# A change to a kernel

A Trainium2 kernel in Tile. Each change is traced through the code before it is run; then its result is given, and at the end why.

## The inputs

From the reference program:

~~~python
D_MODEL = 1024
BATCH = 1
SEQ = 256
DEPTH = 4
N_MIXERS = 3
N_GDN = (DEPTH + 2) // 3
N_SB = (DEPTH + 1) // 3
N_DSA = DEPTH // 3
D_FF = 2816
NORM_EPS = 1e-6
ROPE_THETA = 500000.0
Q_BLOCK = 128
GDN_HEADS = 8
GDN_HEAD_DIM = 128
GDN_DIM = GDN_HEADS * GDN_HEAD_DIM
GDN_CONV = 4
GDN_CHUNK = 64
GDN_IN = 4 * GDN_DIM + 2 * GDN_HEADS
SB_HEADS = 8
SB_HEAD_DIM = 128
SB_DIM = SB_HEADS * SB_HEAD_DIM
DSA_HEADS = 8
DSA_Q_RANK = 384
DSA_KV_RANK = 256
DSA_ROPE_DIM = 32
DSA_NOPE_DIM = 96
DSA_QK_DIM = DSA_ROPE_DIM + DSA_NOPE_DIM
DSA_V_DIM = 128
DSA_IDX_HEADS = 8
DSA_IDX_DIM = 64
DSA_TOPK_MAX = 256
DSA_IN = DSA_Q_RANK + DSA_KV_RANK + DSA_ROPE_DIM + DSA_IDX_DIM + DSA_IDX_HEADS
DEPTH_2 = 2
GRID_W = 64
CTX_LEN = 256
N_SUB = 3
NA_HEADS = 8
NA_HEAD_DIM = 64
NA_KH = 8
NA_KW = 16
ML_HEADS = 4
ML_HEAD_DIM = 128
ML_CHUNK = 128
ROPE_THETA_2 = 10000.0
SG_CHUNK = 128
SG_WIDTH = 2048
SG_GROUPS = 8
NA_WIDTH = NA_HEADS * NA_HEAD_DIM
ML_WIDTH = ML_HEADS * ML_HEAD_DIM
def setup_inputs(seed=0):
    out = dict(first_inputs(seed))
    for name, value in second_inputs(seed + 1).items():
        if name != "x":
            out[name + "_2"] = value
    return out
def setup_inputs(seed=0):
    import zlib
    import numpy as np
    out = dict(_drawn_inputs(seed))
    spreads = {}
    factors = {'dsa_cq_norm': 3.309,
     'dsa_ckv_norm': 8.0,
     'dsa_kidx_norm': 3.391,
     'na_rpb_2': 47.613,
     'ml_head_g_2': 8.0,
     'sg_ln_g_2': 8.0,
     'sg_ln_b_2': 40.959,
     'sg_b_s_2': 3.888}
    for name, (base, spread) in spreads.items():
        noise = np.random.default_rng([zlib.crc32(name.encode()), seed]).standard_normal(out[name].shape)
        drawn = base * np.exp(spread * noise) if base else spread * noise
        out[name] = jnp.asarray(drawn.astype(out[name].dtype))
    for name, factor in factors.items():
        out[name] = (out[name] * factor).astype(out[name].dtype)
    return out
~~~

## The kernel

This version passes the check below. Parts that the changes do not touch are left out, as marked.

~~~python
import math
from contextlib import ExitStack, contextmanager
import numpy as np
import concourse.bacc as bacc
import concourse.bass as bass
import concourse.tile as tile
from concourse import bass_utils, mybir
F32 = mybir.dt.float32
F32R = mybir.dt.float32r
AF = mybir.ActivationFunctionType
ALU = mybir.AluOpType
AX = mybir.AxisListType
PSUM = bass.MemoryType.PSUM
D = 1024
NT = 2
FF = 2816
# ... lines 17 to 22 stand in the diff
    out = []
    for cols in groups:
        width = sum(w for _, w in cols)
        nk = min(2 * (1024 // width), rows // 128)
        out.append([(k0, min(nk, rows // 128 - k0), cols)
                    for k0 in range(0, rows // 128, nk)])
    return out
def weave(main, other, every):
    n = 0
    for _ in main:
        n += 1
        if n % every == 0:
            next(other, None)
    for _ in other:
        pass
def staged(n, *stages):
    for step in range(n + len(stages) - 1):
        for s in reversed(range(len(stages))):
            if stages[s] and 0 <= step - s < n:
                stages[s](step - s)
        yield
def skewed(n, *stages):
    for _ in staged(n, *stages):
        pass
def window_bias(rpb):
    rows, width, kw = 4, 64, 16
    cols = np.arange(width)
    first = np.clip(cols - kw // 2, 0, width - kw)
    out = np.full((8, rows, width, rows, width), NEG, rpb.dtype)
    for i in range(rows):
        for a in range(rows):
            for q in range(width):
                ks = first[q] + np.arange(kw)
                out[:, i, q, a, ks] = rpb[:, a - i + 7, ks - q + kw - 1]
    return out.reshape(8, NT, 128, 256).transpose(1, 2, 0, 3)
class Weights:
    def __init__(self, net, name, array, groups):
# ... lines 60 to 64 left out
        self.first = []
        for g in self.groups:
            self.first.append(i)
# ... lines 68 to 77 left out
class Lead:
    def __init__(self, net, gain=None, mod=None, last=None, acc=True):
        self.net, self.gain, self.mod, self.last, self.acc = net, gain, mod, last, acc
        self.x, self.src, self.xts = [None] * NT, [None] * NT, [None] * NT
    def chain(self, t, x):
        net = self.net
        if self.last is not None:
# ... lines 85 to 88 left out
    def flip(self, t):
        if self.xts[t] is None and (self.mod or self.gain is not None):
# ... lines 91 to 94 left out
            self.xts[t] = self.net.transposed(self.src[t], 8, self.gain, shift, acc=self.acc)
# ... lines 96 to 102 left out
class Net:
# ... lines 104 to 113 left out
    def input(self, name, array):
        array = np.ascontiguousarray(array)
        self.arrays[name] = array
        return self.nc.dram_tensor(name, array.shape, mybir.dt.from_np(array.dtype),
                                   kind="ExternalInput").ap()
    def start(self, tc, ctx):
# ... lines 120 to 123 left out
        self.rawp = pool("raw", 3)
        self.hip = pool("whi", 4)
# ... lines 126 to 129 left out
        self.sp = pool("small", 27)
        self.gp = pool("gates", 2)
        self.mp = pool("modacc", 2)
        self.acc = pool("acc", 4, space=PSUM)
# ... lines 134 to 138 left out
        tables = {
            "ident": part == free,
            "ones": np.ones((128, 128)),
            "le": part <= free,
            "lt": part < free,
            "gt": part > free,
            "ge": part >= free,
# ... lines 146 to 162 left out
        self.later = lambda: load("tables", [k for k in tables if k != "ident"])
# ... lines 164 to 168 left out
    def t4(self, shape, name="a", dtype=F32):
        return self.p4.tile(shape, dtype, name=self.uid(name), tag="s4")
# ... lines 171 to 178 left out
    def bank(self, shape=(128, 512), name="p"):
        return self.ps.tile(list(shape), F32, name=self.uid(name), tag="ps")
    def uid(self, s):
        self.n += 1
        return f"{s}_{self.n}"
    def wload(self, w, g, u0=0, u1=None):
        nc = self.nc
        out = []
        for j, (k0, nk, cols) in list(enumerate(w.groups[g]))[u0:u1]:
            width = sum(c for _, c in cols)
            n = nk * width
            raw = self.rawp.tile([128, 2048], F32, name=self.uid("raw"), tag="raw")
            step = -(-nk // 2)
# ... lines 192 to 205 left out
                    hi = self.hip.tile([128, kn, width], F32R, name=self.uid("wh"), tag="wh")
# ... lines 207 to 214 left out
        t.matmul(out, xh, wh, start=start, stop=False)
        t.matmul(out, xh, wl, start=False, stop=False)
        t.matmul(out, xl, wh, start=False, stop=stop)
    def mmk(self, outs, xts, units, c0, c1, first=True, last=True, by_tile=False):
# ... lines 219 to 243 left out
    def split(self, hi, lo, src):
        self.nc.scalar.activation(hi, src, AF.Copy)
        self.nc.vector.tensor_sub(lo, src, hi)
# ... lines 247 to 253 left out
    def transposed(self, x, nk, gain=None, shift=None, name="xt", into=None, acc=False):
        nc = self.nc
        hi, lo = into or self.parts(nk, name)
        for k0 in range(0, nk, 4):
# ... lines 258 to 265 left out
            if gain is not None and shift is not None:
                full = self.t2([128, 4, 128], "xg")
            for k in range(kn):
                if gain is None:
                    b = shift[:, k0 + k:k0 + k + 1]
                    nc.scalar.activation(hi[:, k0 + k], pt[:, k], AF.Identity, bias=b)
                    nc.vector.scalar_tensor_tensor(lo[:, k0 + k], pt[:, k], b, hi[:, k0 + k],
                                                   op0=ALU.add, op1=ALU.subtract)
                    continue
                g = gain[:, k0 + k:k0 + k + 1]
                if shift is None:
                    nc.scalar.activation(hi[:, k0 + k], pt[:, k], AF.Copy, scale=g)
                    nc.vector.scalar_tensor_tensor(lo[:, k0 + k], pt[:, k], g, hi[:, k0 + k],
                                                   op0=ALU.mult, op1=ALU.subtract)
                else:
                    b = shift[:, k0 + k:k0 + k + 1]
                    nc.scalar.activation(hi[:, k0 + k], pt[:, k], AF.Identity, scale=g, bias=b)
                    nc.vector.tensor_scalar(full[:, k], pt[:, k], g, b, op0=ALU.mult, op1=ALU.add)
                    nc.vector.tensor_sub(lo[:, k0 + k], full[:, k], hi[:, k0 + k])
        return hi, lo
    def ffn(self, lead, wgu, wdn, residual, middle=None):
        nc = self.nc
        nch = 6
        x, xts = lead.finish()
        acc = self.accs()
        hts = {}
        rs = None
        def chunk(c):
            nonlocal rs
            for n in range(self.ticks if c else 0):
                if next(self.background, True) and c == 5:
# ... lines 297 to 306 left out
            if c == 0:
                rs = lead.norms()
            for t in range(NT):
                sg = self.t2([128, width], "sg")
                nc.scalar.activation(sg, pgs[t][:, :width], AF.Silu, scale=1.0 if rs is None else rs[t])
# ... lines 312 to 316 left out
            for t in range(NT):
                pu, sg = pus[t], sgs[t]
                h = self.t2([128, width], "h")
                if rs is None:
                    nc.vector.tensor_mul(h, pu, sg)
                else:
                    nc.vector.scalar_tensor_tensor(h, pu, rs[t], sg, op0=ALU.mult, op1=ALU.mult)
# ... lines 324 to 328 left out
        def down(c, n, units, tiles=range(NT)):
            for j, (_, kn, hi, lo) in enumerate(units):
                for k in range(kn):
                    for t in tiles:
                        hh, hl = hts[c, t]
                        kt = kn * j + k
                        self.mm3(acc[t][n], hh[:, kt], hl[:, kt], hi[:, k], lo[:, k], c == 0 and kt == 0, False)
        def last(units, t, order):
            hh, hl = hts[5, t]
            for n, k in order:
                _, _, hi, lo = units[k]
                s = slice(512 * n, 512 * n + 512)
                self.mm3(acc[t][n], hh[:, k], hl[:, k], hi[:, 0, s], lo[:, 0, s], False, k == 1)
# ... lines 342 to 353 left out
        first = self.wload(wdn, 8) if self.extra else []
        u4, u5 = self.wload(wdn, 9), self.wload(wdn, 10)
        for t in range(NT):
            down(4, 0, first, [t])
# ... lines 358 to 361 left out
            self.lead.chain(t, residual(x[t], acc[t], t))
    def accs(self):
        return [[self.acc.tile([128, 512], F32, name=self.uid("acc"), tag="acc") for _ in range(2)]
                for _ in range(NT)]
    def half(self, x, acc, t):
        xn = self.t4([128, D], "x")
        for n in range(2):
            s = slice(n * 512, n * 512 + 512)
            self.nc.vector.scalar_tensor_tensor(xn[:, s], acc[n], 0.5, x[:, s],
                                                op0=ALU.mult, op1=ALU.add)
# ... lines 372 to 386 left out
    def load_x(self, name, a):
        ap = self.input(name, a)
        out = []
        for t in range(NT):
            xt = self.t4([128, D], "x")
            self.nc.sync.dma_start(xt, ap[t * 128:(t + 1) * 128])
            out.append(xt)
        return out
    def project(self, w, g, xts, use, tiles=range(NT)):
        units = self.wload(w, g)
        width = sum(c for _, c in w.groups[g][0][2])
        ps = [self.acc.tile([128, width], F32, name=self.uid("pj"), tag="acc") for _ in tiles]
        self.mmk(ps, [xts[t] for t in tiles], units, 0, width, by_tile=self.fresh)
# ... lines 400 to 405 stand in the diff
        acc = self.accs()
        for n in range(2):
            last = len(w.groups[n])
            for u in range(0, last, 2):
                units = [(k0 % 8, *more) for k0, *more in self.wload(w, n, u, u + 2)]
                parts = [xt[u // 2] if isinstance(xt, list) else xt for xt in xts]
                if n == 0 or u + 2 < last:
                    self.mmk([a[n] for a in acc], parts, units, 0, 512, u == 0, u + 2 == last, by_tile)
                    continue
                for t in range(NT):
                    self.mmk([acc[t][n]], [parts[t]], units[:2], 0, 512, u == 0, False)
                    if t:
                        self.lead.flip(0)
                    self.mmk([acc[t][n]], [parts[t]], units[2:], 0, 512, False, True)
                    self.lead.chain(t, residual(lead.x[t], acc[t], t))
    def full(self, x, acc, t):
        xn = self.t4([128, D], "x")
        for n in range(2):
            s = slice(n * 512, n * 512 + 512)
            self.nc.vector.tensor_add(xn[:, s], acc[n], x[:, s])
# ... lines 426 to 429 left out
    def table_of_log_and_exp(self, after):
        if self.log_exp is None and after is not None:
            with self.tc.issue_after(after.ins):
                self.log_exp = self.nc.scalar.preload_act_table_set("natural_log_exp_and_others")
        with self.tc.issue_after(self.log_exp.ins):
            yield
    def stick_breaking(self, lead, w_in, w_out):
        nc = self.nc
        x, xts = lead.finish()
        rs = lead.norms()
        qt, kt, v = [None] * 2, [None] * 2, [None] * NT
        for t in range(NT):
            v[t] = self.t4([128, 8, 128], "v")
        def heads(g, scale):
            dst = self.t4([128, 4, 256], "qk")
            def use(t, p):
                nat = self.t2([128, 512], "nat")
                nc.scalar.activation(nat, p, AF.Copy, scale=rs[t])
                pt = self.bank((128, 4, 128), "pt")
                for h in range(4):
                    nc.tensor.transpose(pt[:, h], nat[:, h * 128:(h + 1) * 128], self.ident)
                nc.vector.tensor_scalar(dst[:, :, t * 128:(t + 1) * 128], pt, scale, None, op0=ALU.mult)
            self.project(w_in, g, xts, use)
# ... lines 453 to 458 left out
        earlier = self.lt[:, None, :].to_broadcast([128, 2, 128])
        def breaks(g, h):
# ... lines 461 to 463 left out
            la, lb, lf = self.t2([128, 384], "la"), self.t2([128, 384], "lb"), self.t2([128, 384], "lf")
            first = nc.scalar.activation(la, z, AF.Abs)
            with self.table_of_log_and_exp(first):
                nc.scalar.activation(la, la, AF.Exp, scale=-1.0)
                nc.scalar.activation(la, la, AF.Ln, bias=1.0)
            nc.vector.scalar_tensor_tensor(lb, z, 0.0, la, op0=ALU.min, op1=ALU.subtract)
            nc.vector.tensor_sub(lf, lb, z)
            nc.vector.tensor_mul(diag(lf), diag(lf), earlier)
            logs[g, h] = lb, lf
        def weights(g, h):
            lb, lf = logs[g, h]
            s = self.bank((128, 384), "sfx")
            nc.tensor.matmul(s[:, :256], self.gt, lf[:, :256], start=True, stop=False)
            nc.tensor.matmul(s[:, 128:256], self.ones, lf[:, 256:], start=False, stop=True)
            nc.tensor.matmul(s[:, 256:], self.gt, lf[:, 256:], start=True, stop=True)
# ... lines 479 to 482 left out
        def attend(g, h):
            o = self.bank((128, 256), "o")
            hs, lb = 4 * g + h, att[g, h]
            nc.tensor.matmul(o, v[0][:, hs, :], lb[:, :256], start=True, stop=False)
            nc.tensor.matmul(o[:, 128:], v[1][:, hs, :], lb[:, 256:], start=False, stop=True)
            for t in range(NT):
                hi, lo = ots[t]
                self.split(hi[:, hs], lo[:, hs], o[:, t * 128:(t + 1) * 128])
        def values(g):
            def use(t, p):
                nc.scalar.activation(v[t][:, 4 * g:4 * g + 4].rearrange("p a b -> p (a b)"), p,
                                     AF.Copy, scale=rs[t])
            self.project(w_in, 4 + g, xts, use)
# ... lines 496 to 500 left out
        for g in range(2):
            values(g)
# ... lines 503 to 505 left out
    def gdn(self, lead, j):
        nc, inp = self.nc, self.inputs
        H = 8
        w_in = Weights(self, f"gdn_in{j}", inp["gdn_w_in"][j],
                       [[(c, 512)] for c in range(0, 4096, 512)] + [[(4096, 16)]])
        w_out = self.halves(f"gdn_out{j}", inp["gdn_w_out"][j])
        conv = self.small_input(f"gdn_conv{j}",
                                inp["gdn_conv"][j].reshape(4, 24, 128).transpose(2, 1, 0))
        rows = self.small_input(f"gdn_rows{j}", np.broadcast_to(np.concatenate(
            [inp["gdn_a_log"][j], inp["gdn_dt_bias"][j], inp["gdn_norm"][j]]), (128, 144)))
        a_log, dt_bias, norm = rows[:, :8], rows[:, 8:16], rows[:, 16:]
        if j == 0:
            nc.scalar.activation(self.identr, self.ident, AF.Copy)
            nc.scalar.activation(self.beforer, self.before, AF.Copy)
# ... lines 520 to 528 stand in the diff
        bt = lambda a: a.rearrange("p (t h) -> p t h", t=NT)
        for t in range(NT):
            nc.vector.tensor_add(ba[:, t, 8:], ba[:, t, 8:], dt_bias)
        la = nc.scalar.activation(bt(ab), ba[:, :, 8:], AF.Abs)
        self.log_exp = None
        with self.table_of_log_and_exp(la):
            nc.scalar.activation(ab, ab, AF.Exp, scale=-1.0)
            nc.scalar.activation(ab, ab, AF.Ln, bias=1.0)
            nc.scalar.activation(bt(beta), ba[:, :, :8], AF.Exp, scale=-1.0)
            nc.scalar.activation(nega, a_log, AF.Exp)
        nc.vector.tensor_scalar(beta, beta, 1.0, None, op0=ALU.add)
        nc.vector.reciprocal(beta, beta)
        nc.vector.scalar_tensor_tensor(bt(sp), ba[:, :, 8:], 0.0, bt(ab), op0=ALU.max, op1=ALU.add)
        for t in range(NT):
            nc.vector.scalar_tensor_tensor(bt(g)[:, t], bt(sp)[:, t], -1.0, nega, op0=ALU.mult, op1=ALU.mult)
        pg = self.bank((128, 16), "pg")
        nc.tensor.matmul(pg[:, :8], self.gt, g[:, :8], start=True, stop=True)
        nc.tensor.matmul(pg[:, 8:], self.le, g[:, 8:], start=True, stop=True)
        e_last = nc.scalar.activation(gs[:, 5], pg, AF.Exp)
        wide = lambda a: a[:, :, None].to_broadcast([128, H, 128])
        flat = lambda a: a.rearrange("p a b -> p (a b)")
        lt_, qm = [], []
        for t in range(NT):
            ht = slice(t * 8, t * 8 + 8)
            gm = self.t4([128, H, 128], "gm")
            nc.vector.tensor_mul(gm, self.le[:, None, :].to_broadcast([128, H, 128]), wide(g[:, ht]))
            qm.append(self.t4([128, H, 128], "dec"))
            lt_.append(self.t4([128, H, 128], "lt"))
            for n in range(2):
                seg = self.bank((128, 4, 128), "seg")
                nc.tensor.matmul(flat(seg), self.gt, flat(gm[:, 4 * n:4 * n + 4]), start=True, stop=False)
                nc.tensor.matmul(flat(seg), self.identr, self.beforer[:, None, :].to_broadcast([128, 4, 128]),
                                 start=False, stop=True)
                e_last = nc.scalar.activation(qm[t][:, 4 * n:4 * n + 4], seg, AF.Exp)
        kq = [[self.t4([128, 4, 2, 128], "kq") for _ in range(2)] for _ in range(NT)]
        def conv_group(g6, table, g2=None, which=0):
            nat = [self.t2([128, 512], "nat") for _ in range(NT)]
            def use(t, p):
                nc.scalar.activation(nat[t], p, AF.Copy, scale=rs[t])
            self.project(w_in, g6, xts, use)
            ys = []
            for pr in range(2):
# ... lines 571 to 576 left out
                for c in range(2):
                    taps = conv[:, 4 * g6 + 2 * pr + c, :]
                    nc.scalar.activation(y[:, c], pt[:, c], AF.Copy, scale=taps[:, 3:4])
                    for s in range(1, 4):
                        nc.vector.scalar_tensor_tensor(y[:, c, s:], pt[:, c, :256 - s], taps[:, 3 - s:4 - s],
                                                       y[:, c, s:], op0=ALU.mult, op1=ALU.add)
                with self.tc.issue_after(table.ins):
                    if g2 is None:
# ... lines 585 to 593 left out
        def squares(g2, which):
            pn = self.bank((128, NT, 4), "pn")
            for t in range(NT):
                sq = self.t2([128, 4, 128], "sq")
                nc.scalar.activation(sq, kq[t][g2][:, :, which, :], AF.Square)
                for c in range(4):
                    nc.tensor.matmul(pn[:, t, c:c + 1], sq[:, c], self.ones[:, :1], start=True, stop=True)
            sc = 128.0 if which else 1.0
            n = nrm[:, which, :, 4 * g2:4 * g2 + 4]
            nc.vector.tensor_scalar(n, pn, sc, sc * EPS, op0=ALU.mult, op1=ALU.add)
            if not which:
                nc.vector.tensor_copy(bt(inv_nk)[:, :, 4 * g2:4 * g2 + 4], n)
            nc.gpsimd.tensor_tensor(n, n, self.mhalf[:, :, None].to_broadcast([128, NT, 4]), op=ALU.pow)
# ... lines 607 to 610 left out
        kd = self.t4([128, H, 128], "kd")
        def products(g2):
# ... lines 613 to 616 left out
            for pr in range(2):
                for t in range(NT):
# ... lines 619 to 622 left out
                    hs = slice(4 * g2 + 2 * pr, 4 * g2 + 2 * pr + 2)
                    for c in range(2):
                        h = hs.start + c
                        nc.vector.scalar_tensor_tensor(lt_[t][:, h], pk[:, c, 0], bt(bnn)[:, t, h:h + 1],
                                                       qm[t][:, h], op0=ALU.mult, op1=ALU.mult)
                    nc.vector.tensor_mul(qm[t][:, hs], pk[:, :, 1], qm[t][:, hs])
# ... lines 629 to 631 left out
            nc.vector.tensor_mul(kd[:, g4], pt, ed[:, g4, None].to_broadcast([128, 4, 128]))
# ... lines 633 to 639 left out
        vn = [self.t4([128, H, 128], "vn") for _ in range(NT)]
        zs = [self.t4([128, H, 128], "z") for _ in range(NT)]
        def rest():
            for g2 in range(2):
                ys = conv_group(4 + g2, e_last)
                yield
                for t in range(NT):
# ... lines 647 to 649 left out
                    nc.vector.tensor_mul(vn[t][:, 4 * g2:4 * g2 + 4], pt, inv_nk[
                        :, 8 * t + 4 * g2:8 * t + 4 * g2 + 4, None].to_broadcast([128, 4, 128]))
                yield
            for g2 in range(2):
                def use(t, p):
                    zt = zs[t][:, 4 * g2:4 * g2 + 4]
                    with self.tc.issue_after(e_last.ins):
                        nc.scalar.activation(flat(zt), p, AF.Silu, scale=rs[t])
                    nc.vector.tensor_mul(zt, zt, norm[:, None, :].to_broadcast([128, 4, 128]))
                self.project(w_in, 6 + g2, xts, use)
                yield
        weave(self.inverses(lt_), rest(), 2)
# ... lines 662 to 716 left out
    def head_rstd(self, o, nh, scale=None, eps=EPS):
# ... lines 718 to 727 left out
        nc.gpsimd.tensor_tensor(ss, ss, self.mhalf.to_broadcast([128, nh]), op=ALU.pow)
        return ss
    def inverses(self, lts):
        nc = self.nc
        H = 8
        quads = [slice(32 * c, 32 * c + 32) for c in range(4)]
        small = lambda name: self.t1([128, H, 32], name)
# ... lines 735 to 813 left out
    def dsa(self, lead):
        nc, inp = self.nc, self.inputs
        H, TOPK = 8, 64
        w_in = Weights(self, "dsa_in", inp["dsa_w_in"][0], [[(384, 360)], [(0, 384)]])
# ... lines 818 to 831 left out
        x, xts = lead.finish()
        rs = lead.norms()
# ... lines 834 to 851 left out
        def keys(t, p):
# ... lines 853 to 858 left out
            raw = self.t1([128, 1, 64], "kir")
# ... lines 860 to 922 left out
        scale = 128 ** -0.5
# ... lines 924 to 931 left out
        def head_queries(g):
            def use(t, p):
                nat, src = self.t2([128, 4, 128], "qn"), self.t1([128, 4, 32], "qs")
                p = p.rearrange("p (a b) -> p a b", a=4)
                nc.scalar.activation(nat, p, AF.Copy, scale=rq[t])
                nc.vector.tensor_copy(src, nat[:, :, :32])
                rotate(nat, src, t, 16, 0)
                flip(nat, qt[g], t, scale)
            self.project(w_uq, g, cqts, use)
        def head_keys(g):
            def use(t, p):
                nat = self.t2([128, 4, 128], "kn")
                nc.scalar.activation(nat[:, :, 32:], p.rearrange("p (a b) -> p a b", a=4), AF.Copy, scale=rkv[t])
                nc.vector.tensor_copy(nat[:, :, :32], krope[:, t, None, :].to_broadcast([128, 4, 32]))
                flip(nat, kt[g], t, 1.0)
            self.project(w_uk, g, ckts, use)
        def head_values(g):
            def use(t, p):
                nc.scalar.activation(v[t][:, 4 * g:4 * g + 4].rearrange("p a b -> p (a b)"), p,
                                     AF.Copy, scale=rkv[t])
# ... lines 952 to 954 left out
        def scores(h):
# ... lines 956 to 1053 left out
    def modulation(self):
# ... lines 1055 to 1059 left out
        for l in range(2):
# ... lines 1061 to 1078 left out
            for term in range(9):
# ... lines 1080 to 1082 left out
                for n in range(2):
                    accs = [self.mp.tile([128, 512], F32, name=self.uid("ma"), tag="ma") for _ in who]
                    for u, (k0, nk, _) in enumerate(w.groups[2 * term + n]):
                        for a in range(0, nk, 2):
                            raw = self.gp.tile([128, 2, 512], F32, name=self.uid("mr"), tag="gate")
# ... lines 1088 to 1109 left out
    def row(self, col, scale=1.0):
# ... lines 1111 to 1126 left out
        for _ in range(n):
            if next(self.filler, True):
                self.quota -= 1
    def context_ffn(self, wgu, wdn):
# ... lines 1131 to 1136 left out
        xts = [(self.tc4([128, 8, 128], F32R), self.tc4([128, 8, 128], F32R)) for _ in range(NT)]
        yield from self.modulated_context([load(t) for t in range(NT)], 0, xts)
# ... lines 1139 to 1144 left out
        for c in range(6):
# ... lines 1146 to 1155 left out
            for t in range(NT):
                nc.vector.tensor_mul(sgs[t], ps[t], sgs[t])
                ht = self.gp.tile([128, 2, width // 128, 128], F32R, name=self.uid("ch"), tag="gate")
                hts.append(self.transposed(sgs[t], width // 128, into=(ht[:, 0], ht[:, 1])))
            yield False
            units = None
            for n in range(2):
                if units is None or c < 5:
                    units = self.wload(wdn, 2 * c + n)
                ps = [self.acc.tile([128, 512], F32, name=self.uid("cd"), tag="acc") for _ in range(NT)]
                s = slice(512 * n, 512 * n + 512)
                for j, (_, kn, hi, lo) in enumerate(units):
# ... lines 1168 to 1174 left out
                for t in range(NT):
                    if c == 0:
                        nc.scalar.activation(out[t][:, s], ps[t], AF.Copy)
                    else:
                        nc.vector.tensor_add(out[t][:, s], ps[t], out[t][:, s])
                yield n == 1
        gate = self.row(self.mods[0, 1][:, 16:24], 0.5)
        xs = [load(t) for t in range(NT)]
        yield False
        for t, x in enumerate(xs):
            nc.vector.tensor_mul(out[t], out[t], gate)
            nc.vector.tensor_add(out[t], out[t], x)
        yield False
        self.context = [(self.tc4([128, 8, 128], F32R), self.tc4([128, 8, 128], F32R)) for _ in range(NT)]
        yield from self.modulated_context(out, 1, self.context)
    def modulated_context(self, x, j, into):
        mod = self.mods[0, 1][:, 24 * j:24 * j + 16]
        xs = []
        for t in range(NT):
            r = self.rstd(x[t], D)
            xs.append(self.t4([128, D], "xs"))
            self.nc.vector.tensor_scalar(xs[t], x[t], r, None, op0=ALU.mult)
        yield False
        for t in range(NT):
            self.transposed(xs[t], 8, mod[:, 8:], mod[:, :8], into=into[t])
    def gated(self, x, acc, t):
        xn = self.t4([128, D], "x")
        for n in range(2):
            s = slice(n * 512, n * 512 + 512)
            self.nc.vector.tensor_mul(xn[:, s], acc[n], self.gate[:, s])
            self.nc.vector.tensor_add(xn[:, s], xn[:, s], x[:, s])
        return xn
    def modulated_ffn(self, lead, l, j):
        first = (l, j) == (0, 0)
        if first:
            self.even = self.even_weights()
            ctx = self.context_gates(*self.even)
        def middle(c):
            if c == 3:
                if first:
                    self.memory = self.context_memory(*ctx)
# ... lines 1216 to 1223 left out
    def spatial_gating(self, lead):
        nc, inp = self.nc, self.inputs
        w_in = self.halves("sg_in", inp["sg_w_in_2"][0])
# ... lines 1227 to 1230 left out
        _, xts = lead.finish()
        ws = self.t4([128, 8, 128], "ws")
        nc.sync.dma_start(ws, self.input("sg_ws", inp["sg_w_s_2"][0].transpose(1, 0, 2)))
        wst = self.t4([128, 8, 128], "wst")
        for n in range(2):
# ... lines 1236 to 1238 left out
            nc.scalar.activation(wst[:, 4 * n:4 * n + 4], pt, AF.Copy)
        uv = [[self.t4([128, 1024], "uv") for _ in range(4)] for _ in range(NT)]
        def activations(g):
            def use(t, p):
                nc.scalar.activation(uv[t][g // 2][:, 512 * (g % 2):512 * (g % 2) + 512], p, AF.Gelu_apprx_tanh)
            self.project(w_in, g, xts, use)
        for g in (4, 5, 6, 7, 0, 1, 2, 3):
            activations(g)
        gain = [self.t4([128, 1024], "lng") for _ in range(2)]
        bias = [self.t4([128, 1024], "lnb") for _ in range(2)]
# ... lines 1249 to 1253 left out
        for t in range(NT):
# ... lines 1255 to 1259 left out
            nc.vector.tensor_scalar(r, mv[:, 1:2], EPS, None, op0=ALU.add)
            nc.gpsimd.tensor_tensor(r, r, self.mhalf, op=ALU.pow)
            for n in range(2):
                v = uv[t][2 + n]
                nc.vector.tensor_scalar(v, v, mv[:, :1], r, op0=ALU.subtract, op1=ALU.mult)
                nc.vector.tensor_mul(v, v, gain[n])
                nc.vector.tensor_add(v, v, bias[n])
                for h in range(2):
# ... lines 1268 to 1272 left out
                    for g in range(2):
                        gg = 4 * n + 2 * h + g
                        u = uv[t][n][:, 512 * h + 256 * g:512 * h + 256 * g + 256]
                        nc.vector.scalar_tensor_tensor(u, pm[:, 256 * g:256 * g + 256], bs[:, gg:gg + 1], u,
                                                       op0=ALU.add, op1=ALU.mult)
                yts[t][n] = self.transposed(uv[t][n], 8, name="yt")
        self.project_out(w_out, yts, lead, self.gated)
    def even_weights(self):
        inp = self.inputs
        w = Weights(self, "mix_in", inp["mix_w_in_2"][0],
                    [[(c, 512)] for c in range(0, 3584, 512)] + [[(3584, 16)]])
        b = self.cols_input("ml_gate_b", np.broadcast_to(inp["ml_gate_b_2"][0].reshape(16), (128, 16)))
        return w, b
    def memory_gates(self, w, b, xts):
# ... lines 1287 to 1295 stand in the diff
            nc.vector.tensor_copy(lf[:, t], pick(1)[:, t])
        first = nc.scalar.activation(la, lf, AF.Abs)
        self.log_exp = None
        with self.table_of_log_and_exp(first):
            nc.scalar.activation(la, la, AF.Exp, scale=-1.0)
            nc.scalar.activation(la, la, AF.Ln, bias=1.0)
        nc.vector.scalar_tensor_tensor(lf, lf, 0.0, la, op0=ALU.min, op1=ALU.subtract)
        return li, lf
    def context_keys(self, w):
        nc = self.nc
# ... lines 1306 to 1312 stand in the diff
        kb, vb = self.tc4([128, NT, 4, 128]), self.tc4([128, NT, 4, 129])
        self.project(w, 4, xts, lambda t, p: nc.scalar.activation(
            kb[:, t].rearrange("p a b -> p (a b)"), p, AF.Copy, scale=128 ** -0.5))
        nc.vector.memset(vb[:, :, :, 128:], 1.0)
        self.project(w, 5, xts, lambda t, p: nc.scalar.activation(
            vb[:, t, :, :128], p.rearrange("p (a b) -> p a b", a=4), AF.Copy))
        return kb, vb, *self.memory_gates(w, b, xts)
    def context_memory(self, kb, vb, li, lf):
# ... lines 1321 to 1323 left out
        m(pw[:, 0, 0], self.gt, lf[:, 0, 0], start=True, stop=False)
        m(pw[:, 0, 0], self.ones, lf[:, 1, 0], start=False, stop=True)
        m(pw[:, 0, 1], self.lt, lf[:, 0, 1], start=True, stop=True)
        m(pw[:, 1, 0], self.gt, lf[:, 1, 0], start=True, stop=True)
        m(pw[:, 1, 1], self.lt, lf[:, 1, 1], start=True, stop=False)
        m(pw[:, 1, 1], self.ones, lf[:, 0, 1], start=False, stop=True)
        wt = self.t1([128, NT, 8], "wt")
        flat = lambda a: a.rearrange("p t d h -> p t (d h)")
        nc.vector.tensor_add(wt, flat(pw), flat(li))
        pm = self.bank((128, 512))
        m(pm[:8, 256:257], flat(lf)[:, 0], self.ones[:, :1], start=True, stop=False)
        m(pm[:8, 256:257], flat(lf)[:, 1], self.ones[:, :1], start=False, stop=True)
        for t in range(NT):
            nc.tensor.transpose(pm[:8, t * 128:(t + 1) * 128], wt[:, t], self.ident)
# ... lines 1338 to 1340 left out
        nc.vector.tensor_scalar(dg[:8], self.ident[:8, :8], mx[:8], None, op0=ALU.mult)
        pb = self.bank((128, 8))
        m(pb, self.ones[:8, :], dg[:8], start=True, stop=True)
        m0 = self.cp.tile([128, 8], F32, name="m0")
        nc.vector.tensor_copy(m0, pb)
        nc.vector.tensor_sub(wt, wt, m0[:, None, :].to_broadcast([128, NT, 8]))
        with self.table_of_log_and_exp(None):
            nc.scalar.activation(wt, wt, AF.Exp)
        mem = [self.t4([128, 4, 129], "mem") for _ in range(2)]
        for d in range(2):
            ka = self.gp.tile([128, NT, 4, 128], F32, name=self.uid("ka"), tag="gate")
            nc.vector.tensor_mul(ka, kb, wt[:, :, 4 * d:4 * d + 4, None].to_broadcast([128, NT, 4, 128]))
            for n in range(2):
                pc = self.bank((128, 2, 129))
                for h in range(2):
                    for t in range(NT):
                        m(pc[:, h], ka[:, t, 2 * n + h], vb[:, t, 2 * n + h], start=t == 0, stop=t == 1)
                nc.scalar.activation(mem[d][:, 2 * n:2 * n + 2], pc, AF.Copy)
        return mem, m0
    def flipped_heads(self, p, dst, t, scale):
        nc = self.nc
        nat = self.t2([128, 512], "nat")
        nc.scalar.activation(nat, p, AF.Copy, scale=scale)
        self.flip4(nat, dst, t)
# ... lines 1365 to 1369 left out
    def even_mixer(self, lead):
        nc, inp = self.nc, self.inputs
        (w, b), (mem, m0) = self.even, self.memory
# ... lines 1373 to 1381 left out
        bias = self.input("na_bias", window_bias(inp["na_rpb_2"][0]))
        _, xts = lead.finish()
        qa, ka = self.t4([128, 4, 256], "qa"), self.t4([128, 4, 256], "ka")
        va = self.t4([128, NT, 512], "va")
        biases = {}
        def load_bias(g):
            for t in range(NT):
# ... lines 1389 to 1404 stand in the diff
            def use(t, p):
                src, nat = self.t2([128, 4, 64, 2], "src"), self.t2([128, 4, 64, 2], "nat")
                tmp = self.t2([128, 2, 4, 64], "rt")
                nc.scalar.activation(src.rearrange("p h c s -> p (h c s)"), p, AF.Copy, scale=scale)
                cos, sin = (rope[:, t, i, None, :].to_broadcast([128, 4, 64]) for i in range(2))
                u, v = src[:, :, :, 0], src[:, :, :, 1]
                nc.vector.tensor_mul(tmp[:, 0], v, sin)
                nc.vector.tensor_mul(tmp[:, 1], u, sin)
                nc.vector.tensor_mul(nat[:, :, :, 0], u, cos)
                nc.vector.tensor_mul(nat[:, :, :, 1], v, cos)
                nc.vector.tensor_sub(nat[:, :, :, 0], nat[:, :, :, 0], tmp[:, 0])
                nc.vector.tensor_add(nat[:, :, :, 1], nat[:, :, :, 1], tmp[:, 1])
# ... lines 1417 to 1445 stand in the diff
            a = self.t2([128, 3, 128], "am")
            tri = self.lt if d else self.gt
            for blk, t in ((0, 0), (2, 1)):
                nc.vector.tensor_scalar(a[:, blk], tri, f(t), None, op0=ALU.mult)
                nc.vector.scalar_tensor_tensor(a[:, blk], self.ident, li[:, t, d, h:h + 1], a[:, blk],
                                               op0=ALU.mult, op1=ALU.add)
            nc.vector.tensor_scalar(a[:, 1], self.ones, f(1 - d), None, op0=ALU.mult)
            wide = lambda b0, b1: a[:, b0:b1].rearrange("p a b -> p (a b)")
            lw = logw[i] = self.bank((128, 384), "lw")
            if d == 0:
                m(lw[:, :128], self.le, a[:, 0], start=True, stop=True)
                m(lw[:, 128:], self.le, wide(1, 3), start=True, stop=False)
                m(lw[:, 128:256], self.ones, a[:, 0], start=False, stop=True)
            else:
                m(lw[:, 256:], self.ge, a[:, 2], start=True, stop=True)
                m(lw[:, :256], self.ge, wide(0, 2), start=True, stop=False)
                m(lw[:, 128:256], self.ones, a[:, 2], start=False, stop=True)
            if d == 0:
                s = self.bank((128, 512), "qk")
                for t in range(NT):
                    m(s[:, 256 * t:256 * t + 256], qb[:, h, 128 * t:128 * t + 128], kb[:, h], start=True, stop=True)
                qk[h] = self.t2([128, 512], "qk")
                nc.scalar.activation(qk[h], s, AF.Copy)
        def weigh(i):
            h, d = divmod(i, 2)
            lw = logw[i]
            dg = lw.rearrange("p (b c) -> p b c", b=3)[:, ::2, :]
            mask = (self.before if d else self.after)[:, None, :].to_broadcast([128, 2, 128])
            nc.vector.tensor_add(dg, dg, mask)
            wl = lin[:, 4 * d + h]
            sm = small[i] = self.ts(12)
# ... lines 1477 to 1480 left out
            nc.vector.tensor_scalar(ex[:, :2], mt, -1.0, None, op0=ALU.mult)
# ... lines 1482 to 1487 left out
            p = prob[i] = self.t2([128, 384], "p")
            for t in range(NT):
# ... lines 1490 to 1492 left out
                nc.vector.scalar_tensor_tensor(p[:, c], qk[h][:, at:at + n], 1.0, wgt[:, c], op0=ALU.mult,
                                               op1=ALU.mult, accum_out=row[:, t:t + 1])
        def flips(i):
            pt = self.bank((128, 3, 128), "pt")
            for k in range(3):
                nc.tensor.transpose(pt[:, k], prob[i][:, 128 * k:128 * k + 128], self.ident)
            prob[i] = self.t2([128, 3, 128], "pT")
            nc.scalar.activation(prob[i], pt, AF.Copy)
        def read(i):
            h, d = divmod(i, 2)
            pn, pi = self.bank((128, NT, 128), "pn"), self.bank((128, NT, 129), "pi")
            for t in range(NT):
                b0, b1 = blocks[d, t]
                for blk in range(b0, b1):
                    s = (0, 0, 1)[blk] if d == 0 else (0, 1, 1)[blk]
                    m(pn[:, t], prob[i][:, blk], vb[:, s, h], start=blk == b0, stop=blk == b1 - 1)
                m(pi[:, t], qb[:, h, 128 * t:128 * t + 128], mem[d][:, h], start=True, stop=True)
            sm = small[i]
            row, em, wi = sm[:, 6:8], sm[:, 8:10], sm[:, 10:12]
            tmp = self.t2([128, NT, 129], "tmp")
            for t in range(NT):
                nc.scalar.activation(tmp[:, t], pi[:, t], AF.Copy, scale=wi[:, t:t + 1])
# ... lines 1515 to 1520 left out
            for t in range(NT):
                if d == 0:
                    nc.vector.tensor_scalar(hs[:, t, h], tmp[:, t, :128], den[:, t:t + 1], None, op0=ALU.mult)
                else:
                    nc.vector.scalar_tensor_tensor(hs[:, t, h], tmp[:, t, :128], den[:, t:t + 1], hs[:, t, h],
                                                   op0=ALU.mult, op1=ALU.add)
        ots = [[], []]
        att, att_t, pair = {}, {}, {}
# ... lines 1529 to 1535 stand in the diff
            s = self.acc.tile([128, 512], F32, name=self.uid("s"), tag="acc")
            kx = self.kvx[0]
            q = qa[half, j, 128 * t:128 * t + 128]
            m(s[:, :256], q, ka[half, j], start=True, stop=True)
            m(s[:, 256:], q, kx[half, j], start=True, stop=True)
            nc.vector.tensor_add(s[:, :256], s[:, :256], biases[h // 4, t][:, h % 4])
            mx, d = self.ts(1), self.ts(1)
# ... lines 1543 to 1547 left out
            nc.vector.tensor_scalar(p, p, d, None, op0=ALU.mult)
        def att_flips(i):
# ... lines 1550 to 1556 left out
            if t:
                nc.scalar.activation(dst, pt, AF.Copy)
            else:
                nc.vector.tensor_copy(dst, pt)
        def att_read(i):
# ... lines 1562 to 1565 left out
            if h % 2 == 0:
                pair["o"] = self.acc.tile([128, 256], F32, name=self.uid("o"), tag="acc")
            o = pair["o"]
            for k in range(4):
                v = (va if k < 2 else self.kvx[1])[:, k % 2, 64 * h:64 * h + 64]
                m(o[half], v, att_t[h][:, k], start=k == 0, stop=k == 3)
            if h % 2:
                for t in range(NT):
                    self.split(ots[0][t][:, 0, j], ots[0][t][:, 1, j], o[:, t * 128:(t + 1) * 128])
        def memory():
            yield from staged(8, log_weights, weigh, flips, read)
            for t in range(NT):
                rn = self.head_rstd(hs[:, t], 4)
                nc.vector.tensor_mul(hs[:, t], hs[:, t], rn[:, :, None].to_broadcast([128, 4, 128]))
                nc.vector.tensor_mul(hs[:, t], hs[:, t], so[:, t].rearrange("p (a b) -> p a b", a=4))
                yield
        def out(u, n, tiles=range(NT), units=None):
            units = units or self.wload(w_out, n, u, u + 1)
# ... lines 1584 to 1600 stand in the diff
            ot = ots[1][t]
            self.transposed(hs[:, t].rearrange("p a b -> p (a b)"), 4, into=(ot[:, 0], ot[:, 1]))
        for t in range(NT):
            out(1, 0, [t], units[0])
            if t:
                self.lead.flip(0)
            out(1, 1, [t], units[1])
            self.lead.chain(t, self.gated(lead.x[t], acc[t], t))
class DownWeights(Weights):
    def __init__(self, net, name, array):
        packed = np.zeros((11, 128, 2048), np.float32)
        self.groups, self.first = [], list(range(11))
# ... lines 1613 to 1620 left out
def launch(inputs, program, out_shapes):
    nc = bacc.Bacc("TRN2", target_bir_lowering=False, num_devices=1)
    net = Net(nc, inputs)
    outs = [nc.dram_tensor(f"out_{i}", s, F32, kind="ExternalOutput").ap()
            for i, s in enumerate(out_shapes)]
    with tile.TileContext(nc) as tc, ExitStack() as ctx:
        net.start(tc, ctx)
        program(net, *outs)
# ... lines 1629 to 1638 left out
~~~

## The check

Each version is built for the chip and then run in the instruction-level simulator with its race detector on. The run must end, and the outputs must be finite and agree with the reference within bounds. A version can fail by a data race, a semaphore race, a deadlock, NaN or inf, wrong values, a read of memory that it has not written, or a refusal by the build. The simulator fills memory that was never written with NaN and refuses most reads of bytes that still belong to an earlier tile. Tile gives a tile its slot at its first write; tiles of one tag take their slots in the order in which the code first writes them, while other ready work may be reordered; a deadlock over slots is found when the kernel is built.

## Change 1, to the kernel above

~~~diff
--- before.py
+++ after.py
@@ -17,6 +17,7 @@
 EPS = 1e-6
 FILL = (1, 1, 1, 2, 4)
 QUOTA = (1, 1, 2, 2)
+ORDER = "mpmpmpmpmpmpaampaaamaamaamaamaaamaamopp"
 TICKS = (5, 5)
 NEG = -1e30
 def units_of(rows, groups):
@@ -400,6 +401,20 @@
         self.fresh = False
         for t, p in zip(tiles, ps):
             use(t, p)
+    def project_gates(self, w, g, xts, use):
+        nc = self.nc
+        raw = self.rawp.tile([128, 2048], F32, name=self.uid("raw"), tag="raw")
+        nc.sync.dma_start(raw[:, :128], w.ap[w.first[g]][:, :128])
+        wt = self.hip.tile([128, 8, 2, 16], F32R, name=self.uid("wh"), tag="wh")
+        self.split(wt[:, :, 0], wt[:, :, 1], raw[:, :128].rearrange("p (k c) -> p k c", k=8))
+        p = self.acc.tile([128, NT, 32], F32, name=self.uid("pj"), tag="acc")
+        for t, (xh, xl) in enumerate(xts):
+            for k in range(8):
+                nc.tensor.matmul(p[:, t], xh[:, k], wt[:, k].rearrange("p a b -> p (a b)"),
+                                 start=k == 0, stop=False)
+                nc.tensor.matmul(p[:, t, :16], xl[:, k], wt[:, k, 0], start=False, stop=k == 7)
+        for t in range(NT):
+            use(t, p[:, t, :16], p[:, t, 16:])
     def project_out(self, w, xts, lead, residual, by_tile=False):
         while self.quota > 0:
             self.fill()
@@ -520,9 +535,10 @@
         x, xts = lead.finish()
         rs = lead.norms()
         ba = self.t1([128, NT, 16], "ba")
-        def gates(t, p):
-            nc.vector.tensor_scalar(ba[:, t], p, rs[t], None, op0=ALU.mult)
-        self.project(w_in, 8, xts, gates)
+        def gates(t, p, rest):
+            nc.scalar.activation(ba[:, t], p, AF.Copy, scale=rs[t])
+            nc.vector.scalar_tensor_tensor(ba[:, t], rest, rs[t], ba[:, t], op0=ALU.mult, op1=ALU.add)
+        self.project_gates(w_in, 8, xts, gates)
         gs = self.t1([128, 8, 16], "gs")
         beta, g, sp, ab = gs[:, 0], gs[:, 1], gs[:, 2], gs[:, 3]
         nega, ed, ec, et = gs[:, 4, :8], gs[:, 5, :8], gs[:, 5, 8:], gs[:, 6, :8]
@@ -1287,9 +1303,10 @@
         nc = self.nc
         g = self.t1([128, NT, 16], "mg")
         li, lf, la = (self.t1([128, NT, 2, 4], n) for n in ("li", "lf", "la"))
-        def use(t, p):
+        def use(t, p, rest):
             nc.vector.tensor_add(g[:, t], p, b)
-        self.project(w, 7, xts, use)
+            nc.vector.tensor_add(g[:, t], rest, g[:, t])
+        self.project_gates(w, 7, xts, use)
         pick = lambda i: g.rearrange("p t (h d s) -> p s t d h", h=4, d=2, s=2)[:, i]
         for t in range(NT):
             nc.vector.tensor_copy(li[:, t], pick(0)[:, t])
@@ -1306,7 +1323,9 @@
         kx, vx = self.kvx = [self.gp.tile(shape, F32, name=self.uid("kvx"), tag="gate")
                              for shape in ([128, 4, 256], [128, NT, 512])]
         self.project(w, 1, self.context, lambda t, p: self.flipped_heads(p, kx, t, 1.0))
+        yield
         self.project(w, 2, self.context, lambda t, p: nc.scalar.activation(vx[:, t], p, AF.Copy))
+        yield
     def context_gates(self, w, b):
         nc = self.nc
         xts = self.context
@@ -1389,16 +1408,10 @@
                 biases[g, t] = self.tc4([128, 4, 256])
                 nc.sync.dma_start(biases[g, t], bias[t, :, 4 * g:4 * g + 4])
         load_bias(0)
-        self.project(w, 0, xts, lambda t, p: self.flipped_heads(p, qa, t, 0.125))
-        self.project(w, 1, xts, lambda t, p: self.flipped_heads(p, ka, t, 1.0))
-        self.context_keys(w)
-        load_bias(1)
         so = self.t4([128, NT, 512], "so")
         def out_gate(t, p):
             nc.scalar.activation(so[:, t], p, AF.Sigmoid)
             nc.vector.tensor_mul(so[:, t], so[:, t], head_g)
-        self.project(w, 6, xts, out_gate)
-        li, lf = self.memory_gates(w, b, xts)
         qb, kb = self.t4([128, 4, 256], "qb"), self.t4([128, 4, 256], "kb")
         vb = self.t4([128, NT, 4, 128], "vb")
         def rotated(dst, scale):
@@ -1417,29 +1430,41 @@
                 self.flip4(nat.rearrange("p h c s -> p (h c s)"), dst, t)
             return use
         lin = self.t1([128, 8, NT], "lin")
-        hs, prob, logw, qk, small = None, {}, {}, {}, {}
+        hs = self.t4([128, NT, 4, 128], "hs")
+        prob, logw, qk, small = {}, {}, {}, {}
         blocks = {(0, 0): (0, 1), (0, 1): (1, 3), (1, 0): (0, 2), (1, 1): (2, 3)}
         cols = lambda d, t: slice(128 * blocks[d, t][0], 128 * blocks[d, t][1])
+        self.project(w, 3, xts, rotated(qb, 1.0))
+        li, lf = self.memory_gates(w, b, xts)
+        self.project(w, 4, xts, rotated(kb, 128 ** -0.5))
+        flat = lambda a: a.rearrange("p t d h -> p t (d h)")
+        pl = self.bank((128, NT, 2, 4))
+        m(pl[:, 0, 0], self.le, lf[:, 0, 0], start=True, stop=True)
+        m(pl[:, 0, 1], self.ge, lf[:, 0, 1], start=True, stop=False)
+        m(pl[:, 0, 1], self.ones, lf[:, 1, 1], start=False, stop=True)
+        m(pl[:, 1, 0], self.le, lf[:, 1, 0], start=True, stop=False)
+        m(pl[:, 1, 0], self.ones, lf[:, 0, 0], start=False, stop=True)
+        m(pl[:, 1, 1], self.ge, lf[:, 1, 1], start=True, stop=True)
+        nc.vector.tensor_add(lin.rearrange("p a t -> p t a"), flat(pl),
+                             m0[:, None, :].to_broadcast([128, NT, 8]))
         def projections():
-            self.project(w, 2, xts, lambda t, p: nc.scalar.activation(va[:, t], p, AF.Copy))
+            self.project(w, 0, xts, lambda t, p: self.flipped_heads(p, qa, t, 0.125))
             yield
-            self.project(w, 3, xts, rotated(qb, 1.0))
-            yield
-            flat = lambda a: a.rearrange("p t d h -> p t (d h)")
-            pl = self.bank((128, NT, 2, 4))
-            m(pl[:, 0, 0], self.le, lf[:, 0, 0], start=True, stop=True)
-            m(pl[:, 0, 1], self.ge, lf[:, 0, 1], start=True, stop=False)
-            m(pl[:, 0, 1], self.ones, lf[:, 1, 1], start=False, stop=True)
-            m(pl[:, 1, 0], self.le, lf[:, 1, 0], start=True, stop=False)
-            m(pl[:, 1, 0], self.ones, lf[:, 0, 0], start=False, stop=True)
-            m(pl[:, 1, 1], self.ge, lf[:, 1, 1], start=True, stop=True)
-            nc.vector.tensor_add(lin.rearrange("p a t -> p t a"), flat(pl),
-                                 m0[:, None, :].to_broadcast([128, NT, 8]))
-            self.project(w, 4, xts, rotated(kb, 128 ** -0.5))
+            self.project(w, 1, xts, lambda t, p: self.flipped_heads(p, ka, t, 1.0))
             yield
             self.project(w, 5, xts, lambda t, p: nc.scalar.activation(
                 vb[:, t].rearrange("p a b -> p (a b)"), p, AF.Copy))
             yield
+            yield from self.context_keys(w)
+            load_bias(1)
+            self.project(w, 2, xts, lambda t, p: nc.scalar.activation(va[:, t], p, AF.Copy))
+            yield
+            self.project(w, 6, xts, out_gate)
+            half_parts(0)
+            yield
+            for n in range(2):
+                out(0, n)
+                yield
         def log_weights(i):
             h, d = divmod(i, 2)
             f = lambda t: lf[:, t, d, h:h + 1]
@@ -1529,7 +1554,6 @@
         def half_parts(n):
             for t in range(NT):
                 ots[n].append(self.t4([128, 2, 4, 128], "ot", F32R))
-        half_parts(0)
         def scores(i):
             h, t = divmod(i, 2)
             half, j = slice(64 * (h % 2), 64 * (h % 2) + 64), h // 2
@@ -1584,17 +1608,18 @@
             parts = [(ots[u][t][:, 0], ots[u][t][:, 1]) for t in tiles]
             self.mmk([acc[t][n] for t in tiles], parts, [(k0 % 4, *more) for k0, *more in units],
                      0, 512, u == 0, u == 1)
-        def outs():
-            for n in range(2):
-                out(0, n)
-                yield
-        later = projections()
-        next(later)
-        weave(staged(16, scores, None, att_flips, att_read), later, 4)
+        turns = {"m": memory(), "a": staged(16, scores, None, att_flips, att_read), "p": projections()}
+        acc = None
+        for step in ORDER:
+            if step == "o":
+                for _ in turns["a"]:
+                    pass
+                acc = self.accs()
+            else:
+                next(turns[step], None)
         self.rows(0, 1)
-        hs = self.t4([128, NT, 4, 128], "hs")
-        acc = self.accs()
-        weave(memory(), outs(), 4)
+        for _ in turns["m"]:
+            pass
         half_parts(1)
         units = [self.wload(w_out, n, 1, 2) for n in range(2)]
         for t in range(NT):
~~~

### Trace

1. Hunks in order.
- `ORDER`: a string of turns, no memory.
- `project_gates`: one `raw` tile (3 slots), one `wh` tile (4 slots), one `acc` PSUM tile `[128, 2, 32]`.
- `gdn` gates and `memory_gates`: `use` takes two PSUM slices; writes `ba` and `g`.
- `context_keys`: becomes a generator of two yields; `kvx` in tag `gate`.
- `even_mixer`: projections 3, gates and 4 come first, `lin` and `pl` move out of the generator, `hs` is named early; projections 0, 1, 5, context keys, 2, 6, `half_parts(0)` and `out(0, n)` form one generator.
- The tail: three generators driven by `ORDER`; `accs()` at "o"; `rows(0, 1)` after it.

2. Arithmetic of `project_gates`. The old `mm3` sums xh·wh + xh·wl + xl·wh. The new code sends `wt[:, k]` as 32 columns: columns 0-15 get xh·wh, 16-31 get xh·wl, and the second matmul adds xl·wh to columns 0-15. `use` receives `p[:, t, :16]` and `p[:, t, 16:]` and adds them. The three terms are all there.
The width is 16, so `min(2 * (1024 // 16), 8)` = 8: one unit of 8·16 = 128 values, which is `raw[:, :128]`. The packing of `Weights` is left out; the view "p (k c)" matches the `[128, kn, width]` order of `wh` in `wload`.

3. PSUM bits. For t=0, k=0, `start=True` on 32 columns clears the bank's bits and sets these 32; the following xl matmul, k=0, with start False accumulates on set bits. At k=7 the last matmul has `stop` on 16 columns only. Does the missing stop on columns 16-31 matter? The Trainium skill's PSUM page says that `last_mm` has no observable effect on hardware. At t=1, `start` clears the t=0 bits, but no t=0 matmul remains and TensorE writes land in issue order. Data stays. The tile takes 256 bytes, inside one bank. Likely closed.

4. Operands. `split` writes `wt` as F32R on ScalarE and VectorE from SBUF, with step 32; both matmul operands are F32R. In `gdn`, ScalarE writes `ba[:, t]` from PSUM, then `scalar_tensor_tensor(ba[:, t], rest, rs[t], ba[:, t], ...)` has one PSUM tensor input: rest·rs + ba. In `memory_gates`, p + b, then rest + g; again one PSUM input each. Tile serializes the two engines on that bank, since both go through the same tile. No write to `g` is missing.
`project_gates` leaves `self.fresh` alone, so the next `project` may run by tile. A 512-wide group has nk=4 twice, step 2, so four `wh` tiles against four slots; the whole group fits.

5. Counts of `ORDER`. "mpmpmpmpmpmp" gives 6 m and 6 p; "aamp" gives 2 a, m7, p7; "aaam" 5 a, m8; "aam" three times gives 11 a, m11; "aaam" 14 a, m12; "aam" 16 a, m13; then "o", p8, p9.
`projections` yields: 1 after group 0, 2 after group 1, 3 after group 5, 4 and 5 inside `context_keys`, 6 after group 2, 7 after group 6 and `half_parts(0)`, 8 and 9 after `out(0, 0)` and `out(0, 1)`. So `out` first runs at p8, after `acc = self.accs()`; the closure sees the list and not None.

6. Is everything written before the memory turns read it? m1 runs `log_weights(0)`: `qb`, `kb`, `li`, `lf` are written before any turn. m2 runs `weigh(0)`, which reads `lin`, written just above. m4 runs `read(0)`, which reads `vb`; three p precede m4 and p3 writes `vb`. `hs` is first written there, with d=0, and d=1 adds in `read(1)` at m5. `staged(8, ...)` of four stages has 11 yields, so m12 and m13 are the head norm for t=0 and t=1, which read `so`, written at p7, before m8. All ordered.

7. Attention turns. The first a follows p6: `qa` (p1), `ka` (p2), `kvx[0]` (p4), `kvx[1]` (p5), `load_bias(1)` and `va` (p6). `load_bias(0)` precedes all. Step 3 is the first `att_read`, the third a being step 2, so it comes after p7 where `half_parts(0)` fills `ots[0]`. Total steps 16+3 = 19; 16 a's, and "o" drains three. p8 then reads complete `ots[0]`. Closed.
Names: `m` is now called in the function body, earlier than before; every function-level line from 1382 on is printed and none defines it, so it stands earlier, in the omitted 1373-1381 as `m0` and `mem` are.

8. Slots of `acc` (4). Projections use 2, p7 comes before any `o`. Between turns at most one `pair["o"]` is open while `scores` takes one `s`. At "o" all are read, so `accs()` can take four. Memory turns use only `bank`. Then `rows(0, 1)` runs with all four `acc` slots held, whereas it used to run before `accs()`. Does it need an `acc` tile? Its lines are left out; nothing printed shows it, so nothing follows.

9. Slots of `ps`. Between memory steps one `logw` bank is open; `read` adds two, `flips` one, `log_weights` two after `weigh` has finished the old bank. The peak is three. `flipped_heads` and attention flips take one that is read at once.

10. Slots of `s4`. The pool size is left out, so old and new peaks are compared, counting `xts` as four either way. Old, when group 5 is projected at attention step 12: x 2, `xts` 4, `qa ka va so qb kb vb` 7, `mem` 2, `ots` 2 = 17. New, at p7: x 2, `xts` 4, the same 7, `hs` 1, `mem` 2 = 16, `ots` not yet written. After p7 `xts` frees four. So the moved `hs` does not raise the peak.
Tag `gate`: `kvx` takes both slots as before. `biases`: the second pair is still written after the last context read.

11. Two-KiB tiles. Memory keeps `qk`, `prob` before and after the flip, 3 across turns; attention may keep 2 more if its weights lie there. These were sequential and now overlap: about 6 or 7 at peak, the pool size being left out. `stick_breaking` also keeps several per head in flight. Small tiles: 12-wide `sm` stays open for two or three i, against 27. No excess is shown.

12. Activation tables. `Sigmoid` at p7 now falls among Exp work, after the explicit preload. Could Exp read a missing entry afterwards? The Trainium skill's ScalarE page says a back-end pass puts a load before every activation that needs one; the `Silu` after `e_last` in `gdn` relies on that too. It costs time only.

13. Weighing. No fault is shown. The riskiest new access is `read(0)` on `vb` at m4, closed by p3 in `ORDER`; next is the accumulation in columns 16-31, closed by the start at k=0. What remains open is slot pressure: the overlap of 2-KiB tiles, and `rows` after `accs()`. A failure there would be a deadlock, but the forecast is a pass.

Verdict before the run: it passes the check (chance of passing: 79 in 100).

### Result

The version passed the check.

## Why change 1 passed

A near version read memory that it had not written, or went out of bounds:

~~~text
RuntimeError: Attempt to read data for sbuf tensor ot_4466_23136 (id: 3601) accessed memory that's potentially conflicting with
  - x_4230_21973 (line 171, 
~~~

From that version to this one:

~~~diff
--- before.py
+++ after.py
@@ -1613,9 +1613,12 @@
         for step in ORDER:
             if step == "o":
+                for _ in turns["a"]:
+                    pass
                 acc = self.accs()
             else:
                 next(turns[step], None)
         self.rows(0, 1)
-        assert all(next(g, None) is None for g in turns.values())
+        for _ in turns["m"]:
+            pass
         half_parts(1)
         units = [self.wload(w_out, n, 1, 2) for n in range(2)]
~~~

The weakest place is the attention generator. `staged(16, scores, None, att_flips, att_read)` makes 16 + 4 - 1 = 19 steps, and `ORDER` holds only sixteen "a" turns. After them `att_read` has run for i = 0 to 12. The missing calls, 13 to 15, cover the end of head 6 and all of head 7. On odd heads `att_read` writes `ots[0][t][:, 0, j]` and `[:, 1, j]`; with `j` likely `h // 2`, as in `scores`, slice 3 of both `ot` tiles would be missing.

At "o" the line `for _ in turns["a"]` with `pass` runs those three steps, then `acc = self.accs()`. Only afterwards do the two last "p" turns call `out(0, n)`, which reads `ots[0]`.

The near version lacks that loop. Its `assert` could not protect: it stands after the "p" turns, and these generators yield None, so `next(g, None) is None` holds while steps remain. Its message names an `ot` tensor whose read touches bytes of an `x` tile; that fits slice 3 unwritten in a reused slot, though the slice itself is likely.

The rule, a tile's bytes must be written before they are read, comes from the check. The earlier kernel was protected by `weave(staged(...), later, 4)`, which ran attention to its end before `outs()`.

On a chip. No chip run of this version is shown, and a pass in the simulator leaves that open.

The trace in hindsight. The forecast was right. Step 7 decided it: "Total steps 16+3 = 19; 16 a's, and "o" drains three", ahead of p8. Recounted: 16 "a", 13 "m" and 9 "p" turns; memory yields 11 + 2 = 13 and `projections` yields 9. One remark is false and decides nothing: step 7 places `m0` and `mem` in the omitted lines 1373-1381, but the printed line just before them, `(w, b), (mem, m0) = self.even, self.memory`, defines both. Step 13, however, named `read(0)` on `vb` as riskiest, while the near version broke at the drain. Steps 8, 10 and 11 rested on left-out lines: `rows` and the pool sizes. The result settles for the build and simulator that `rows(0, 1)` after `self.accs()` and the overlapped 2-KiB tiles cause no deadlock or overflow. Step 7 also took `m` to be defined in left-out lines, which the run bears out.

To carry over. When a turn string replaces loops that ran staged generators to their end, count steps as n + stages - 1 against the turns, and check that the generator is drained before the first reader of its output. An assert that compares `next(g, None)` with None cannot detect leftovers in a generator that yields None.
